# A change to a kernel

A Trainium2 kernel in Tile. Each change is traced through the code before it is run; then its result is given, and at the end why.

## The inputs

From the reference program:

~~~python
D_MODEL = 2048
BATCH = 1
SEQ = 256
DEPTH = 1
HEAD_DIM = 128
N_ATTN_HEADS = 8
ATTN_WIDTH = N_ATTN_HEADS * HEAD_DIM
CONV_CHANNELS = D_MODEL - ATTN_WIDTH
CONV_GROUPS = 8
MIX_WIDTH = ATTN_WIDTH + CONV_CHANNELS
IN_COLS = 3 * ATTN_WIDTH + 2 * CONV_CHANNELS
MOBA_BLOCK = 256
MOBA_TOPK = 3
Q_CHUNK = 64
CONV_WIDTH = 31
D_FF = 4 * D_MODEL
RMS_EPS = 1e-6
LN_EPS = 1e-5
kernel_name = 'hybrid_moba_conformer_layer'
_drawn_inputs = setup_inputs
def setup_inputs(seed: int = 0) -> dict:
    key = jax.random.key(seed)
    ks = jax.random.split(key, 14)
    f32 = jnp.float32
    def nrm(k, shape, scale):
        return jax.random.normal(k, shape, f32) * scale
    def gain(k, shape):
        return 1.0 + 0.02 * jax.random.normal(k, shape, f32)
    return {
        'x': nrm(ks[0], (BATCH, SEQ, D_MODEL), 1.0),
        'g_mix_pre': gain(ks[1], (DEPTH, D_MODEL)),
        'w_in': nrm(ks[2], (DEPTH, D_MODEL, IN_COLS), D_MODEL ** -0.5),
        'b_glu': nrm(ks[3], (DEPTH, 2 * CONV_CHANNELS), 0.02),
        'w_dw': nrm(ks[4], (DEPTH, CONV_WIDTH, CONV_CHANNELS), CONV_WIDTH ** -0.5),
        'b_dw': nrm(ks[5], (DEPTH, CONV_CHANNELS), 0.02),
        'ln_conv_g': gain(ks[6], (DEPTH, CONV_CHANNELS)),
        'ln_conv_b': nrm(ks[7], (DEPTH, CONV_CHANNELS), 0.02),
        'w_out': nrm(ks[8], (DEPTH, MIX_WIDTH, D_MODEL), MIX_WIDTH ** -0.5),
        'g_mix_post': gain(ks[9], (DEPTH, D_MODEL)),
        'g_ffn_pre': gain(ks[10], (DEPTH, D_MODEL)),
        'w_ff1': nrm(ks[11], (DEPTH, D_MODEL, D_FF), D_MODEL ** -0.5),
        'w_ff2': nrm(ks[12], (DEPTH, D_FF, D_MODEL), D_FF ** -0.5),
        'g_ffn_post': gain(ks[13], (DEPTH, D_MODEL)),
    }
def setup_inputs(seed=0):
    import zlib
    import numpy as np
    out = dict(_drawn_inputs(seed))
    spreads = {}
    factors = {'g_mix_pre': 3.007,
     'b_glu': 3.7,
     'ln_conv_g': 12.554,
     'ln_conv_b': 13.633,
     'g_mix_post': 3.733,
     'g_ffn_pre': 13.565,
     'g_ffn_post': 17.232,
     'b_dw': 5.899}
    for name, (base, spread) in spreads.items():
        noise = np.random.default_rng([zlib.crc32(name.encode()), seed]).standard_normal(out[name].shape)
        drawn = base * np.exp(spread * noise) if base else spread * noise
        out[name] = __import__('jax').numpy.asarray(drawn.astype(out[name].dtype))
    for name, factor in factors.items():
        out[name] = (out[name] * factor).astype(out[name].dtype)
    return out
~~~

## The kernel

This version passes the check below.

~~~python
from collections import deque
from contextlib import ExitStack
from functools import partial
import concourse.bass as bass
import concourse.tile as tile
from concourse import mybir
from concourse.masks import make_identity
from concourse._compat import with_exitstack
F32 = mybir.dt.float32
F32R = mybir.dt.float32r
BF16 = mybir.dt.bfloat16
AF = mybir.ActivationFunctionType
ALU = mybir.AluOpType
AX = mybir.AxisListType
P = 128
S = 256
NT = S // P
D = 2048
KD = D // P
AW = 1024
NH = 8
HD = 128
CC = 1024
GC = CC // P
CW = 31
PAD = CW - 1
FF = 8192
G = 512
CH = 1024
RMS_EPS = 1e-6
LN_EPS = 1e-5
MASKED = -1e36
@with_exitstack
def tile_hybrid_layer(
    ctx: ExitStack,
    tc: tile.TileContext,
    x: bass.AP,
    xt: bass.AP,
    vecs: bass.AP,
    weights: bass.AP,
    g_mix_post: bass.AP,
    g_ffn_post: bass.AP,
    out: bass.AP,
):
    nc = tc.nc
    x2, out2 = x[0], out[0]
    const = ctx.enter_context(tc.tile_pool(name="const", bufs=1))
    wpool = ctx.enter_context(tc.tile_pool(name="wpool", bufs=1))
    apool = ctx.enter_context(tc.tile_pool(name="apool", bufs=1))
    stat = ctx.enter_context(tc.tile_pool(name="stat", bufs=2))
    pmain = ctx.enter_context(tc.tile_pool(name="pmain", bufs=2, space=bass.MemoryType.PSUM))
    paux = ctx.enter_context(tc.tile_pool(name="paux", bufs=4, space=bass.MemoryType.PSUM))
    ones = const.tile([P, P], F32, name="ones")
    nc.vector.memset(ones, 1.0)
    eps4 = const.tile([P, 1], F32, name="eps4")
    nc.vector.memset(eps4, 4.0 * RMS_EPS)
    warm = const.tile([P, 1], F32, name="warm")
    nc.scalar.activation(warm, eps4, AF.Sigmoid)
    ph2 = None
    def aux(name):
        return paux.tile([P, G], F32, tag="aux", name=name)
    for _ in range(WARM):
        nc.tensor.matmul(aux("warm")[:, :P], ones, ones, start=True, stop=True)
    def acc():
        return pmain.tile([P, 2, G], F32, tag="mm", name="mm")
    due = {}
    fillers = deque()
    rate, credit = [RATE[0]], [0]
    clock = [0]
    def later(n, fn, *args):
        due.setdefault(clock[0] + n, deque()).append((fn, args))
    def tick():
        clock[0] += 1
        for fn, args in due.pop(clock[0], ()):
            fn(*args)
        credit[0] = min(credit[0] + rate[0], len(fillers))
        while credit[0] >= 1:
            credit[0] -= 1
            fillers.popleft()()
    low_engines = [(nc.vector,)]
    chunks = [0]
    words = [0]
    def load_raw(nk, width):
        n = nk * width
        chunk, at = divmod(words[0], CH)
        words[0] += n
        raw = wpool.tile([P, CH], F32, tag="raw", name="raw", bufs=RAW_BUFS)
        tc.keep_in_program_order(nc.sync.dma_start(raw[:, :n], weights[chunk, :, at:at + n]))
        return raw[:, :n]
    def load_w(nk, width):
        n = nk * width
        def view(t):
            return t[:, :n].rearrange("p (k c) -> p k c", k=nk)
        raw = load_raw(nk, width)
        hi = wpool.tile([P, CH], F32R, tag="whi", name="whi", bufs=SPLIT_BUFS)
        lo = wpool.tile([P, CH], F32R, tag="wlo", name="wlo", bufs=SPLIT_BUFS)
        nc.scalar.activation(hi[:, :n], raw, AF.Copy)
        chunks[0] += 1
        low_engines[0][chunks[0] % len(low_engines[0])].tensor_sub(lo[:, :n], raw, hi[:, :n].bitcast(F32))
        return view(hi), view(lo)
    def mm_rows(ps, a, ak, t, wh, wl, nk, first, last, pin=False):
        tok = slice(t * P, (t + 1) * P)
        for j in range(nk):
            h, l = a[:, ak + j, 0, tok], a[:, ak + j, 1, tok]
            m = nc.tensor.matmul(ps, h, wh[:, j, :], start=first and j == 0, stop=False)
            if pin and j == 0:
                tc.keep_in_program_order(m)
            nc.tensor.matmul(ps, h, wl[:, j, :], start=False, stop=False)
            nc.tensor.matmul(ps, l, wh[:, j, :], start=False, stop=last and j == nk - 1)
    def group_rows(a, ak0, nk, stagger=0, on_first=None, during=(), on_half=None):
        ps = acc()
        pt = [ps[:, t, :] for t in range(NT)]
        if on_half:
            pt[1] = [aux("half")[:, :S] for _ in range(2)]
        elif stagger:
            pt[1] = acc()[:, 1, :]
        def second(half, ak, wh, wl, first, last):
            cs = slice(half * S, (half + 1) * S)
            mm_rows(pt[1][half], a, ak, 1, wh[:, :, cs], wl[:, :, cs], 2, first, last)
        held = []
        for k in range(0, nk, 2):
            wh, wl = load_w(2, G)
            first, last = k == 0, k == nk - 2
            mm_rows(pt[0], a, ak0 + k, 0, wh, wl, 2, first, last)
            if k >= nk - 2 * stagger:
                held.append((ak0 + k, wh, wl, first, last))
            elif on_half:
                for half in range(2):
                    second(half, ak0 + k, wh, wl, first, last)
            else:
                mm_rows(pt[1], a, ak0 + k, 1, wh, wl, 2, first, last)
            if not (last and held):
                tick()
        if held:
            on_first(pt[0])
        if on_half:
            for half in range(2):
                for args in held:
                    second(half, *args)
                on_half(half, pt[1][half])
        elif held:
            for n, (ak, wh, wl, first, last) in enumerate(held):
                mm_rows(pt[1], a, ak, 1, wh, wl, 2, first, last, pin=True)
                if n < len(during):
                    during[n]()
                tick()
        return pt[1] if stagger else ps
    def mm_cols(ps, a, ak, wh, wl, nk, first, last, tok=slice(0, S), low=True, pin=False):
        for j in range(nk):
            st, en = first and j == 0, last and j == nk - 1
            def with_high(b):
                o = ps[:, b, :].rearrange("p (h s) -> p h s", h=2)
                m = nc.tensor.matmul(o[:, :, tok], wh[:, j, b * P:(b + 1) * P], a[:, ak + j, :, tok],
                                     start=st, stop=en)
                if pin and j == 0 and b == 0:
                    tc.keep_in_program_order(m)
            def with_low(b):
                if low:
                    nc.tensor.matmul(ps[:, b, :S], wl[:, j, b * P:(b + 1) * P], a[:, ak + j, 0, :],
                                     start=False, stop=False)
            for fn in ((with_low, with_high) if en else (with_high, with_low)):
                fn(0)
                fn(1)
    def group_cols(a):
        ps = acc()
        for c in range(KD // 4):
            mm_cols(ps, a, 4 * c, *load_w(4, 2 * P), 4, c == 0, c == KD // 4 - 1)
            tick()
        return ps
    def mm_words(ps, a, ak, nk, first, last):
        w = load_raw(nk, 2 * P).rearrange("p (k c) -> p k c", k=nk)
        for j in range(nk):
            for b in range(2):
                nc.tensor.matmul(ps[:, b, :S], w[:, j, b * P:(b + 1) * P], a[:, ak + j, :],
                                 start=first and j == 0, stop=last and j == nk - 1)
    def group_words(a):
        ps = acc()
        for c in range(KD // 4):
            mm_words(ps, a, 4 * c, 4, c == 0, c == KD // 4 - 1)
            tick()
        return ps[:, :, :S]
    def first_cols(a, during, done):
        ps, held = (acc(), acc()), []
        per = KD // 4
        for n in range(2 * per):
            g, c = divmod(n, per)
            args = (ps[g], a, 4 * c, *load_w(4, 2 * P), 4, c == 0, c == per - 1)
            if n < len(during):
                mm_cols(*args[:-1], False, tok=slice(0, P), low=False)
                during[n]()
                held.append(args)
            if n < len(during) - 1:
                continue
            for args in (held if n < len(during) else (args,)):
                if n < len(during):
                    mm_cols(*args[:-2], False, args[-1], tok=slice(P, S), pin=True)
                else:
                    mm_cols(*args)
                if args[0] is ps[0] and args[-1]:
                    done(ps[0])
                tick()
        return ps[1]
    def merged(pool, ps, z=None, scale=1.0):
        tb = pool.tile([P, 2, S], F32, tag="tb", name="tb", bufs=2)
        nc.scalar.activation(tb, ps[:, :, S:], AF.Copy, scale=scale)
        if z is None:
            z = pool.tile([P, 2, S], F32, tag="z", name="z", bufs=4 if pool is ph2 else 2)
        nc.vector.scalar_tensor_tensor(z, ps[:, :, :S], scale, tb, op0=ALU.mult, op1=ALU.add)
        return z
    def over(a, n):
        return a[:, None, :].to_broadcast([P, n, S])
    def rsqrt_row(ss, prev4, name):
        v4 = stat.tile([P, 1], F32, name=f"v4_{name}")
        nc.vector.tensor_scalar(v4, ss, -4.0 / D, prev4, op0=ALU.mult, op1=ALU.subtract)
        y = stat.tile([P, 1], F32, name=f"y_{name}")
        nc.scalar.activation(y, ss, AF.Sqrt, scale=4.0 / D, bias=prev4)
        nc.vector.reciprocal(y, y)
        t = stat.tile([P, 1], F32, name=f"t_{name}")
        nc.vector.tensor_scalar(t, v4, y, y, op0=ALU.mult, op1=ALU.mult)
        r = stat.tile([P, 1], F32, name=f"r_{name}")
        nc.vector.tensor_scalar(r, t, 3.0, y, op0=ALU.add, op1=ALU.mult)
        return r
    def sums_before(cols, n, name):
        s = stat.tile([P, 1], F32, name=f"sb_{name}")
        nc.vector.reduce_sum(s, cols[:, :n], axis=AX.X)
        p4 = stat.tile([P, 1], F32, name=f"p4_{name}")
        nc.vector.tensor_scalar(p4, s, 4.0 / D, 4.0 * RMS_EPS, op0=ALU.mult, op1=ALU.add)
        return p4
    def square_sum(dst, src):
        junk = stat.tile([P, G], BF16, name="junk", bufs=1)
        nc.scalar.activation(junk[:, :src.shape[-1]], src, AF.Square, accum_out=dst)
    def token_rows(rs, dst):
        p = aux("prow")
        for t in range(NT):
            nc.tensor.transpose(p[:, t * P:(t + 1) * P], rs[t].to_broadcast([P, P]), ident)
        nc.vector.tensor_copy(dst, p[:, :S])
    cols = const.tile([P, NVEC], F32, name="cols")
    ident = const.tile([P, P], F32, name="ident")
    make_identity(nc, ident)
    def col(name, j):
        return cols[:, VEC_AT[name] + j:VEC_AT[name] + j + 1]
    def tap_col(g, k):
        return col("taps", g * CW + k)
    last_hi = [None]
    def high(dst, kb, src, gain, tok):
        last_hi[0] = nc.scalar.activation(dst[:, kb, 0, tok], src, AF.Copy, scale=gain)
    def low(dst, kb, src, gain, tok):
        nc.vector.scalar_tensor_tensor(dst[:, kb, 1, tok], src, gain,
                                       dst[:, kb, 0, tok].bitcast(F32),
                                       op0=ALU.mult, op1=ALU.subtract)
    xa = apool.tile([P, KD, 2, S], F32R, tag="a", name="xa")
    p1 = ExitStack()
    ph1 = p1.enter_context(tc.tile_pool(name="ph1", bufs=1))
    xg = ph1.tile([P, KD, S], F32, tag="ma", name="xg")
    def x_piece(k0, nk):
        at, to = KD + k0 * S if k0 else 0, KD + (k0 + nk) * S
        tc.keep_in_program_order(nc.sync.dma_start(xraw[:, at:to], xt[:, at:to]))
        v = xraw[:, to - nk * S:to].rearrange("p (k s) -> p k s", k=nk)
        for j in range(nk):
            nc.vector.tensor_scalar_mul(xg[:, k0 + j, :], v[:, j, :], xraw[:, k0 + j:k0 + j + 1])
        sq = ph1.tile([P, 4, S], F32, tag=("v", "pT")[k0 // 4 % 2], name="xsq", bufs=2)
        nc.gpsimd.tensor_mul(sq[:, :nk, :], v, v)
        n = nk
        while n > 1:
            n //= 2
            nc.gpsimd.tensor_add(sq[:, :n, :], sq[:, :n, :], sq[:, n:2 * n, :])
        if k0:
            nc.gpsimd.tensor_add(totx, totx, sq[:, 0, :])
        else:
            nc.gpsimd.tensor_copy(totx, sq[:, 0, :])
    Rx = const.tile([P, S], F32, name="Rx")
    r_x = []
    def lnt(name):
        return ph1.tile([P, S], F32, tag="lnt", name=name, bufs=4)
    totx = lnt("totx")
    def x_columns():
        p = aux("pss")
        for t in range(NT):
            nc.tensor.matmul(p[:, t:t + 1], totx[:, t * P:(t + 1) * P], ones[:, :1], start=True, stop=True)
        for t in range(NT):
            ss = stat.tile([P, 1], F32, name="ssx")
            nc.vector.tensor_copy(ss, p[:, t:t + 1])
            r_x.append(rsqrt_row(ss, eps4, f"x{t}"))
    dist = const.tile([P, 3 * P], F32, name="dist")
    def distances():
        for n, at in ((1, 0), (2, P)):
            tc.keep_in_program_order(
                nc.gpsimd.iota(dist[:, at:at + n * P], pattern=[[1, n * P]], base=-at,
                               channel_multiplier=-1, allow_small_or_imprecise_dtypes=True))
        dmask = ph1.tile([P, 3 * P], F32, tag="sc", name="dmask", bufs=2)
        nc.gpsimd.tensor_scalar(dmask, dist, 0.0, MASKED, op0=ALU.is_gt, op1=ALU.mult)
        nc.gpsimd.tensor_add(dist, dist, dmask)
    def first_groups():
        ps = (acc(), acc())
        z = [ph1.tile([P, 2, S], F32, tag="z", name="z", bufs=2) for _ in range(2)]
        k = 0
        for nk in FIRST:
            x_piece(k, nk)
            for g in range(2):
                mm_words(ps[g], xg, k, nk, k == 0, k + nk == KD)
                tick()
                if k + nk == KD:
                    nc.scalar.activation(z[g], ps[g][:, :, :S], AF.Copy)
            k += nk
        return z
    def split(dst, kb, n, src):
        hi = dst[:, kb:kb + n, 0, :]
        nc.scalar.activation(hi, src, AF.Copy)
        nc.vector.tensor_sub(dst[:, kb:kb + n, 1, :], src, hi.bitcast(F32))
    def split_x():
        token_rows(r_x, Rx)
        for k in range(0, KD, 4):
            xn = ph1.tile([P, 4, S], F32, tag="v", name="xn", bufs=2)
            nc.vector.tensor_mul(xn, xg[:, k:k + 4, :], over(Rx, 4))
            split(xa, k, 4, xn)
    def tap_work(g):
        yp = []
        def first():
            yp.append(aux("yp").rearrange("p (b s) -> p b s", b=2))
            for b in range(2):
                nc.scalar.activation(yp[0][:, b, :], hpad[:, g + b, :S], AF.Identity,
                                     scale=tap_col(g + b, 0), bias=col("bdw", g + b))
        def tap(b, k):
            nc.vector.scalar_tensor_tensor(yp[0][:, b, :], hpad[:, g + b, k:k + S], tap_col(g + b, k),
                                           yp[0][:, b, :], op0=ALU.mult, op1=ALU.add)
        def done():
            nc.scalar.activation(y[:, g:g + 2, :], yp[0], AF.Copy)
        fillers.insert(max(0, len(fillers) - AHEAD), first)
        fillers.extend(partial(tap, b, k) for b in range(2) for k in range(1, CW))
        fillers.append(done)
    def gate_out(z, g):
        sig = ph1.tile([P, 2, S], F32, tag="sig", name="sig")
        for b in range(2):
            nc.scalar.activation(sig[:, b, :], z[:, b, :], AF.Sigmoid, bias=col("bglu", GC + g + b))
        return sig
    def value_out(z, g, sig):
        for b in range(2):
            nc.vector.scalar_tensor_tensor(hpad[:, g + b, PAD:], z[:, b, :], col("bglu", g + b),
                                           sig[:, b, :], op0=ALU.add, op1=ALU.mult)
        tap_work(g)
    def glu(zg, zv, g):
        for z in (zg, zv):
            nc.gpsimd.tensor_mul(z, z, over(Rx, 2))
        value_out(zv, g, gate_out(zg, g))
    xraw = apool.tile([P, GC * (2 * S + PAD)], F32, tag="yx", name="xraw")
    zg, zv = first_groups()
    tc.keep_in_program_order(nc.sync.dma_start(cols, vecs))
    x_columns()
    later(1, split_x)
    distances()
    yx = apool.tile([P, GC * (2 * S + PAD)], F32, tag="yx", name="yx")
    hpad = yx[:, :GC * (S + PAD)].rearrange("p (g s) -> p g s", g=GC)
    y = yx[:, GC * (S + PAD):].rearrange("p (g s) -> p g s", g=GC)
    nc.gpsimd.memset(hpad[:, :, :PAD], 0.0)
    later(4, glu, zg, zv, 0)
    ps = group_words(xg)
    z = ph1.tile([P, 2, S], F32, tag="z", name="z", bufs=2)
    nc.vector.tensor_mul(z, ps, over(Rx, 2))
    low_engines[0], rate[0] = (nc.gpsimd,), RATE[1]
    for i in range(1, 4):
        sig = gate_out(z if i == 1 else merged(ph1, group_cols(xa)), 2 * i)
        value_out(merged(ph1, group_cols(xa)), 2 * i, sig)
    low_engines[0], rate[0] = (nc.vector, nc.gpsimd, nc.gpsimd), RATE[2]
    def head_cols(ps, scale, tag):
        return merged(ph1, ps, ph1.tile([P, 2, S], F32, tag=tag, name=tag), scale)
    def scores(pair, qT, kT, pT):
        sc = ph1.tile([P, 2, 3 * P], F32, tag="sc", name="sc", bufs=2)
        mx = stat.tile([P, 2, 2], F32, name="mx")
        sm = stat.tile([P, 2, 2], F32, name="sm")
        for h in range(2):
            p = aux("psc")
            nc.tensor.matmul(p[:, :P], qT[:, h, :P], kT[:, h, :P], start=True, stop=True)
            nc.tensor.matmul(p[:, P:3 * P], qT[:, h, P:], kT[:, h, :], start=True, stop=True)
            slope = 2.0 ** (-8.0 * (2 * pair + h + 1) / NH)
            nc.vector.scalar_tensor_tensor(sc[:, h, :], dist, slope, p[:, :3 * P],
                                           op0=ALU.mult, op1=ALU.add)
        nc.vector.reduce_max(mx[:, :, 0], sc[:, :, :P], axis=AX.X)
        nc.vector.reduce_max(mx[:, :, 1], sc[:, :, P:], axis=AX.X)
        nc.vector.tensor_scalar_mul(mx, mx, -1.0)
        parts = [(h, t, sc[:, h, :P] if t == 0 else sc[:, h, P:]) for h in range(2) for t in range(NT)]
        for h, t, s in parts:
            nc.scalar.activation(s, s, AF.Exp, bias=mx[:, h, t:t + 1], accum_out=sm[:, h, t:t + 1])
        nc.vector.reciprocal(sm, sm)
        for h, t, s in parts:
            nc.scalar.activation(s, s, AF.Copy, scale=sm[:, h, t:t + 1])
        later(3, weights_t, sc, pT)
    def weights_t(sc, pT):
        for h in range(2):
            p = aux("ppt")
            for j in range(3):
                nc.tensor.transpose(p[:, j * P:(j + 1) * P], sc[:, h, j * P:(j + 1) * P], ident)
            nc.scalar.activation(pT[:, h, :], p[:, :3 * P], AF.Copy)
    def values(half, pTs, v):
        for b in range(2):
            p = aux("pav").rearrange("p (j s) -> p j s", j=2)
            for j in range(2):
                h = 2 * b + j
                hs = slice(h * HD, (h + 1) * HD)
                nc.tensor.matmul(p[:, j, :], v[:, 0, hs], pTs[b][:, j, :2 * P], start=True, stop=False)
                nc.tensor.matmul(p[:, j, P:], v[:, 1, hs], pTs[b][:, j, 2 * P:], start=False, stop=True)
            split(ma, 4 * half + 2 * b, 2, p)
    def channel_mean(src, name):
        tot = lnt(f"tot_{name}")
        nc.vector.reduce_sum(tot, src.rearrange("p g s -> p s g"), axis=AX.X)
        p = aux(f"pm_{name}")
        nc.tensor.matmul(p[:, :S], ones, tot, start=True, stop=True)
        return p[:, :S]
    ysq = hpad[:, :, :S]
    def ln_1():
        mu = lnt("mu")
        nc.vector.tensor_scalar_mul(mu, channel_mean(y, "mu"), 1.0 / CC)
        nc.vector.tensor_sub(y, y, over(mu, GC))
        nc.scalar.activation(ysq, y, AF.Square)
    def ln_2():
        var = channel_mean(ysq, "var")
        v1 = lnt("v1")
        nc.vector.tensor_scalar(v1, var, 1.0 / CC, LN_EPS, op0=ALU.mult, op1=ALU.add)
        rs = lnt("rs")
        nc.scalar.activation(rs, v1, AF.Sqrt)
        nc.vector.reciprocal(rs, rs)
        tn = lnt("tn")
        nc.vector.tensor_mul(tn, rs, rs)
        nc.vector.tensor_mul(tn, tn, v1)
        nc.vector.tensor_scalar(tn, tn, -0.5, 1.5, op0=ALU.mult, op1=ALU.add)
        nc.vector.tensor_mul(rs, rs, tn)
        nc.vector.tensor_mul(y, y, over(rs, GC))
        for g in range(GC):
            last = nc.scalar.activation(ysq[:, g, :], y[:, g, :], AF.Silu,
                                        bias=col("lnb", g), scale=col("lng", g))
        with tc.issue_after(last.ins):
            nc.scalar.activation(warm, eps4, AF.Sqrt)
        for b in range(4):
            split(ma, GC + 2 * b, 2, ysq[:, 2 * b:2 * b + 2, :])
    def ln_when_ready():
        if fillers:
            later(1, ln_when_ready)
        else:
            low_engines[0] = (nc.vector,)
            ln_1()
            later(4, ln_2)
    ma = ph1.tile([P, KD, 2, S], F32R, tag="ma", name="ma")
    for half in range(2):
        pTs = []
        for b in range(2):
            qT = head_cols(group_cols(xa), HD ** -0.5, "qT")
            kT = head_cols(group_cols(xa), 1.0, "kT")
            pT = ph1.tile([P, 2, 3 * P], F32, tag="pT", name="pT", bufs=2)
            pTs.append(pT)
            later(3, scores, 2 * half + b, qT, kT, pT)
        if half:
            later(1, ln_when_ready)
        ps = group_rows(xa, 0, KD)
        v = ph1.tile([P, NT, G], F32, tag="v", name="v", bufs=2)
        nc.scalar.activation(v, ps, AF.Copy)
        later(1, values, half, pTs, v)
    gains = [ph1.tile([P, G], F32, tag=tag, name="gains") for tag in ("qT", "kT", "sig")]
    gains.append(ph1.tile([P, G], F32, tag="z", name="gains", bufs=2))
    for n in range(4):
        nc.gpsimd.dma_start(gains[n], g_mix_post[:, n * G:(n + 1) * G].to_broadcast([P, G]))
    part = []
    for c in range(3):
        ps = group_rows(ma, 0, NH)
        pc = ph1.tile([P, NT, G], F32, tag="v" if c < 2 else "pT", name="part", bufs=2)
        nc.scalar.activation(pc, ps, AF.Copy)
        part.append(pc)
    mg = ph1.tile([P, NT, G], F32, tag="pT", name="mg", bufs=2)
    xs = apool.tile([P, NT, D], F32, tag="yx", name="xs")
    nc.gpsimd.dma_start(xs, x2.rearrange("(t p) d -> p t d", p=P))
    ssq = [stat.tile([P, 4], F32, name=f"ssq{t}") for t in range(NT)]
    for c in range(3):
        ps = group_rows(ma, NH, GC)
        pc = part[c]
        nc.vector.tensor_add(pc, ps, pc)
        for t in range(NT):
            square_sum(ssq[t][:, c:c + 1], pc[:, t, :])
            nc.gpsimd.tensor_mul(pc[:, t, :], pc[:, t, :], gains[c])
    part.append(mg)
    p4m = [None] * NT
    ha = apool.tile([P, KD, 2, S], F32R, tag="a", name="ha")
    r_f = [None] * NT
    def mix_scale(t, ps):
        square_sum(ssq[t][:, 3:4], ps)
        r = rsqrt_row(ssq[t][:, 3:4], p4m[t], f"m{t}")
        for c in range(3):
            hidden(t, r, c)
        tc.keep_in_program_order(nc.vector.tensor_mul(mg[:, t, :], ps, gains[3]))
        hidden(t, r, 3)
    def hidden(t, r, c):
        hs = xs[:, t, c * G:(c + 1) * G]
        nc.vector.scalar_tensor_tensor(hs, part[c][:, t, :], r, hs, op0=ALU.mult, op1=ALU.add)
    def hidden_t(t, c):
        tok = slice(t * P, (t + 1) * P)
        pt = aux("pt")
        blocks = [(kb, pt[:, j * P:(j + 1) * P], col("gffn", kb))
                  for j, kb in enumerate(range(4 * c, 4 * c + 4))]
        for kb, src, gain in blocks:
            nc.tensor.transpose(src, xs[:, t, kb * P:(kb + 1) * P], ident)
        for kb, src, gain in blocks:
            high(ha, kb, src, gain, tok)
        for kb, src, gain in blocks:
            low(ha, kb, src, gain, tok)
    def hidden_scale(t):
        ss = stat.tile([P, 4], F32, name="ssh")
        with tc.issue_after(last_hi[0].ins):
            for c in range(4):
                square_sum(ss[:, c:c + 1], xs[:, t, c * G:(c + 1) * G])
        tot = stat.tile([P, 1], F32, name="toth")
        nc.vector.reduce_sum(tot, ss, axis=AX.X)
        r_f[t] = rsqrt_row(tot, eps4, f"h{t}")
    def before_last():
        for t in range(NT):
            p4m[t] = sums_before(ssq[t], 3, f"m{t}")
    later(2, before_last)
    def turned(t, *cs):
        return lambda: [hidden_t(t, c) for c in cs]
    ps1 = group_rows(ma, 0, KD, stagger=HOLD, on_first=lambda ps: mix_scale(0, ps),
                     during=[turned(0, *cs) for cs in TURN_FIRST])
    with tc.high_priority():
        mix_scale(1, ps1)
    Rf = const.tile([P, S], F32, name="Rf")
    NQ = 4
    QF = FF // NQ
    KQ = QF // P
    ssf = [stat.tile([P, 5], F32, name=f"ssf{t}") for t in range(NT)]
    p4f = [None] * NT
    def relu_squared(z, ua, kb):
        t = ph2.tile([P, 2, S], F32, name="rl", bufs=2)
        nc.vector.scalar_tensor_tensor(t, z, 0.0, over(Rf, 2), op0=ALU.max, op1=ALU.mult)
        nc.scalar.activation(ua[:, kb:kb + 2, 0, :], t, AF.Square)
        nc.gpsimd.tensor_mul(t, t, t)
        nc.vector.tensor_sub(ua[:, kb:kb + 2, 1, :], t, ua[:, kb:kb + 2, 0, :].bitcast(F32))
    low_engines[0] = (nc.gpsimd,)
    clock_1 = clock[0]
    later(5, hidden_scale, 0)
    later(6, hidden_scale, 1)
    later(8, token_rows, r_f, Rf)
    ps_first = []
    def first_done(ps):
        nonlocal ph2, gbc_ffn, fp
        p1.close()
        ph2 = ctx.enter_context(tc.tile_pool(name="ph2", bufs=1))
        gbc_ffn = ph2.tile([P, D], F32, name="gbc_ffn")
        nc.gpsimd.dma_start(gbc_ffn, g_ffn_post.to_broadcast([P, D]))
        fp = ph2.tile([P, NT, D], F32, name="fp")
        ps_first.append(merged(ph2, ps))
    gbc_ffn = fp = None
    ps_b = first_cols(ha, [turned(1, *cs) for cs in TURN_SECOND], first_done)
    ps_first.append(merged(ph2, ps_b))
    low_engines[0] = (nc.vector,)
    def out_part(t, ps, at, n, i):
        fc = fp[:, t, at:at + n]
        nc.vector.tensor_add(fc, ps, fc)
        square_sum(ssf[t][:, i:i + 1], fc)
        nc.gpsimd.tensor_mul(fc, fc, gbc_ffn[:, at:at + n])
    def out_scale(t, i):
        r = rsqrt_row(ssf[t][:, i:i + 1], p4f[t], f"f{t}")
        for a, b in OUT:
            cs = slice(a, b)
            nc.vector.scalar_tensor_tensor(fp[:, t, cs], fp[:, t, cs], r, xs[:, t, cs],
                                           op0=ALU.mult, op1=ALU.add)
            nc.sync.dma_start(out2[t * P:(t + 1) * P, cs], fp[:, t, cs])
    def before_out(t, n):
        p4f[t] = sums_before(ssf[t], n, f"f{t}")
    def out_first(ps):
        out_part(0, ps, 3 * G, G, 3)
        out_scale(0, 3)
    def out_half(half, ps):
        out_part(1, ps, 3 * G + half * S, S, 3 + half)
        if half:
            out_scale(1, 4)
        else:
            before_out(1, 4)
    for q in range(NQ):
        ua = ph2.tile([P, KQ, 2, S], F32R, tag="ua", name="ua")
        for c in range(QF // (2 * P)):
            if q or c > 2:
                relu_squared(merged(ph2, group_cols(ha)), ua, 2 * c)
                continue
            z = ps_first[c] if c < 2 else merged(ph2, group_cols(ha))
            later(max(1, clock_1 + AFTER_SCALE[c] - clock[0]), relu_squared, z, ua, 2 * c)
        for c in range(4):
            end = q == NQ - 1
            fc = fp[:, :, c * G:(c + 1) * G]
            if end and c == 3:
                later(1, before_out, 0, 3)
                group_rows(ua, 0, KQ, stagger=HOLD, on_first=out_first, on_half=out_half)
                continue
            ps = group_rows(ua, 0, KQ)
            if q == 0:
                nc.scalar.activation(fc, ps, AF.Copy)
                continue
            nc.vector.tensor_add(fc, ps, fc)
            if end:
                for t in range(NT):
                    square_sum(ssf[t][:, c:c + 1], fc[:, t, :])
                    nc.gpsimd.tensor_mul(fc[:, t, :], fc[:, t, :], gbc_ffn[:, c * G:(c + 1) * G])
WARM = 6
RAW_BUFS = 4
SPLIT_BUFS = 7
FIRST = (1, 1, 2, 2, 2, 2, 2, 2, 2)
RATE = (2, 5, 3)
AHEAD = 8
HOLD = 6
TURN_FIRST = ((), (0,), (1,), (2,), (3,))
TURN_SECOND = ((), (), (), (0,), (1,), (2, 3))
AFTER_SCALE = (9, 10, 13)
OUT = ((0, 256), (256, 512), (512, 1024), (1024, 1536), (1536, 1792), (1792, 2048))
_VECS = (("gffn", KD), ("bglu", 2 * GC), ("bdw", GC), ("lng", GC), ("lnb", GC),
         ("taps", GC * CW))
VEC_AT = {n: sum(c for _, c in _VECS[:i]) for i, (n, _) in enumerate(_VECS)}
NVEC = sum(c for _, c in _VECS)
def _layout(i):
    import numpy as np
    def block(w, k0, nk, c0, width):
        n = CH // width
        b = w[k0 * P:(k0 + nk) * P, c0:c0 + width].reshape(nk // n, n, P, width)
        return b.transpose(0, 2, 1, 3).reshape(nk // n, P, CH)
    w_in, w_out, w_ff1, w_ff2 = (np.asarray(i[n])[0] for n in ("w_in", "w_out", "w_ff1", "w_ff2"))
    W = 2 * P
    b = []
    cs = [slice(3 * AW + s * CC, 3 * AW + s * CC + W) for s in (1, 0)]
    at, first = 0, []
    for nk in FIRST:
        for c in cs:
            rows = w_in[at * P:(at + nk) * P, c].reshape(nk, P, W)
            first.append(rows.transpose(1, 0, 2).reshape(P, nk * W))
        at += nk
    b.append(np.concatenate(first, axis=1).reshape(P, -1, CH).transpose(1, 0, 2))
    for g in range(1, 4):
        b += [block(w_in, 0, KD, 3 * AW + CC + g * W, W), block(w_in, 0, KD, 3 * AW + g * W, W)]
    for h in range(2):
        for p in range(2):
            b += [block(w_in, 0, KD, s * AW + h * G + p * W, W) for s in range(2)]
        b.append(block(w_in, 0, KD, 2 * AW + h * G, G))
    b += [block(w_out, k0, NH, c * G, G) for k0 in (0, NH) for c in range(3)]
    b.append(block(w_out, 0, KD, 3 * G, G))
    for q in range(4):
        b += [block(w_ff1, 0, KD, q * D + c * W, W) for c in range(D // W)]
        b += [block(w_ff2, q * KD, KD, c * G, G) for c in range(4)]
    def columns(v):
        return np.asarray(v).reshape(-1, P).T
    taps = np.asarray(i["w_dw"])[0].reshape(CW, GC, P).transpose(2, 1, 0).reshape(P, GC * CW)
    vecs = [columns(i[n]) for n in ("g_ffn_pre", "b_glu", "b_dw", "ln_conv_g", "ln_conv_b")]
    x = np.asarray(i["x"])
    return {
        "x": x,
        "xt": np.concatenate([columns(i["g_mix_pre"]),
                              x[0].T.reshape(KD, P, S).transpose(1, 0, 2).reshape(P, KD * S)], axis=1),
        "vecs": np.concatenate(vecs + [taps], axis=1),
        "weights": np.concatenate(b),
        "g_mix_post": np.asarray(i["g_mix_post"]),
        "g_ffn_post": np.asarray(i["g_ffn_post"]),
    }
def kernel(**inputs):
    import numpy as _np
    import concourse.bacc as _bacc
    import concourse.tile as _tile
    from concourse import mybir as _mybir
    from concourse.bass_utils import run_bass_kernel_spmd as _run
    nc = _bacc.Bacc("TRN2", target_bir_lowering=False, num_devices=1)
    arrays, args = {}, []
    for name, a in _layout(inputs).items():
        a = _np.ascontiguousarray(a)
        arrays[f"in_{name}_dram"] = a
        args.append(nc.dram_tensor(f"in_{name}_dram", a.shape, _mybir.dt.from_np(a.dtype),
                                   kind="ExternalInput").ap())
    args.append(nc.dram_tensor("out_0_dram", (1, S, D), F32, kind="ExternalOutput").ap())
    with _tile.TileContext(nc, schedule_with_timeline_sim=True) as tc:
        tile_hybrid_layer(tc, *args)
    r = _run(nc, [arrays], core_ids=[0])
    return r.results[0]["out_0_dram"]
~~~

## The check

Each version is built for the chip and then run in the instruction-level simulator with its race detector on. The run must end, and the outputs must be finite and agree with the reference within bounds. A version can fail by a data race, a semaphore race, a deadlock, NaN or inf, wrong values, a read of memory that it has not written, or a refusal by the build. The simulator fills memory that was never written with NaN and refuses most reads of bytes that still belong to an earlier tile. Tile gives a tile its slot at its first write; tiles of one tag take their slots in the order in which the code first writes them, while other ready work may be reordered; a deadlock over slots is found when the kernel is built.

## Change 1, to the kernel above

~~~diff
--- before.py
+++ after.py
@@ -204,7 +204,7 @@
         tb = pool.tile([P, 2, S], F32, tag="tb", name="tb", bufs=2)
         nc.scalar.activation(tb, ps[:, :, S:], AF.Copy, scale=scale)
         if z is None:
-            z = pool.tile([P, 2, S], F32, tag="z", name="z", bufs=4 if pool is ph2 else 2)
+            z = pool.tile([P, 2, S], F32, tag="z", name="z", bufs=4 if pool is ph2 else 3)
         nc.vector.scalar_tensor_tensor(z, ps[:, :, :S], scale, tb, op0=ALU.mult, op1=ALU.add)
         return z
     def over(a, n):
@@ -234,6 +234,7 @@
         for t in range(NT):
             nc.tensor.transpose(p[:, t * P:(t + 1) * P], rs[t].to_broadcast([P, P]), ident)
         nc.vector.tensor_copy(dst, p[:, :S])
+        return p[:, :S]
     cols = const.tile([P, NVEC], F32, name="cols")
     ident = const.tile([P, P], F32, name="ident")
     make_identity(nc, ident)
@@ -292,7 +293,7 @@
         nc.gpsimd.tensor_add(dist, dist, dmask)
     def first_groups():
         ps = (acc(), acc())
-        z = [ph1.tile([P, 2, S], F32, tag="z", name="z", bufs=2) for _ in range(2)]
+        z = [ph1.tile([P, 2, S], F32, tag="z", name="z", bufs=3) for _ in range(2)]
         k = 0
         for nk in FIRST:
             x_piece(k, nk)
@@ -308,11 +309,11 @@
         nc.scalar.activation(hi, src, AF.Copy)
         nc.vector.tensor_sub(dst[:, kb:kb + n, 1, :], src, hi.bitcast(F32))
     def split_x():
-        token_rows(r_x, Rx)
-        for k in range(0, KD, 4):
-            xn = ph1.tile([P, 4, S], F32, tag="v", name="xn", bufs=2)
-            nc.vector.tensor_mul(xn, xg[:, k:k + 4, :], over(Rx, 4))
-            split(xa, k, 4, xn)
+        R = token_rows(r_x, Rx)
+        for k in range(0, KD, 2):
+            xn = aux("xn").rearrange("p (k s) -> p k s", k=2)
+            nc.vector.tensor_mul(xn, xg[:, k:k + 2, :], over(R, 2))
+            split(xa, k, 2, xn)
     def tap_work(g):
         yp = []
         def first():
@@ -329,7 +330,7 @@
         fillers.extend(partial(tap, b, k) for b in range(2) for k in range(1, CW))
         fillers.append(done)
     def gate_out(z, g):
-        sig = ph1.tile([P, 2, S], F32, tag="sig", name="sig")
+        sig = aux("sig").rearrange("p (b s) -> p b s", b=2)
         for b in range(2):
             nc.scalar.activation(sig[:, b, :], z[:, b, :], AF.Sigmoid, bias=col("bglu", GC + g + b))
         return sig
@@ -352,15 +353,15 @@
     hpad = yx[:, :GC * (S + PAD)].rearrange("p (g s) -> p g s", g=GC)
     y = yx[:, GC * (S + PAD):].rearrange("p (g s) -> p g s", g=GC)
     nc.gpsimd.memset(hpad[:, :, :PAD], 0.0)
-    later(4, glu, zg, zv, 0)
+    later(GATE_AT, glu, zg, zv, 0)
     ps = group_words(xg)
-    z = ph1.tile([P, 2, S], F32, tag="z", name="z", bufs=2)
+    z = ph1.tile([P, 2, S], F32, tag="z", name="z", bufs=3)
     nc.vector.tensor_mul(z, ps, over(Rx, 2))
     low_engines[0], rate[0] = (nc.gpsimd,), RATE[1]
     for i in range(1, 4):
         sig = gate_out(z if i == 1 else merged(ph1, group_cols(xa)), 2 * i)
         value_out(merged(ph1, group_cols(xa)), 2 * i, sig)
-    low_engines[0], rate[0] = (nc.vector, nc.gpsimd, nc.gpsimd), RATE[2]
+    low_engines[0], rate[0] = (nc.vector, nc.gpsimd, nc.gpsimd, nc.gpsimd), RATE[2]
     def head_cols(ps, scale, tag):
         return merged(ph1, ps, ph1.tile([P, 2, S], F32, tag=tag, name=tag), scale)
     def scores(pair, qT, kT, pT):
@@ -401,7 +402,9 @@
             split(ma, 4 * half + 2 * b, 2, p)
     def channel_mean(src, name):
         tot = lnt(f"tot_{name}")
-        nc.vector.reduce_sum(tot, src.rearrange("p g s -> p s g"), axis=AX.X)
+        nc.vector.tensor_add(ysq[:, :4, :], src[:, :4, :], src[:, 4:, :])
+        nc.vector.tensor_add(ysq[:, :2, :], ysq[:, :2, :], ysq[:, 2:4, :])
+        nc.vector.tensor_add(tot, ysq[:, 0, :], ysq[:, 1, :])
         p = aux(f"pm_{name}")
         nc.tensor.matmul(p[:, :S], ones, tot, start=True, stop=True)
         return p[:, :S]
@@ -431,13 +434,12 @@
             nc.scalar.activation(warm, eps4, AF.Sqrt)
         for b in range(4):
             split(ma, GC + 2 * b, 2, ysq[:, 2 * b:2 * b + 2, :])
-    def ln_when_ready():
-        if fillers:
-            later(1, ln_when_ready)
-        else:
-            low_engines[0] = (nc.vector,)
-            ln_1()
-            later(4, ln_2)
+    def normalise():
+        print("normalise at", clock[0])
+        low_engines[0] = (nc.vector,)
+        later(1, ln_1)
+        later(5, ln_2)
+    fillers.append(normalise)
     ma = ph1.tile([P, KD, 2, S], F32R, tag="ma", name="ma")
     for half in range(2):
         pTs = []
@@ -447,16 +449,15 @@
             pT = ph1.tile([P, 2, 3 * P], F32, tag="pT", name="pT", bufs=2)
             pTs.append(pT)
             later(3, scores, 2 * half + b, qT, kT, pT)
-        if half:
-            later(1, ln_when_ready)
         ps = group_rows(xa, 0, KD)
         v = ph1.tile([P, NT, G], F32, tag="v", name="v", bufs=2)
         nc.scalar.activation(v, ps, AF.Copy)
         later(1, values, half, pTs, v)
-    gains = [ph1.tile([P, G], F32, tag=tag, name="gains") for tag in ("qT", "kT", "sig")]
-    gains.append(ph1.tile([P, G], F32, tag="z", name="gains", bufs=2))
+    gains = [ph1.tile([P, G], F32, tag=tag, name="gains") for tag in ("qT", "kT")]
+    gains += [ph1.tile([P, G], F32, tag="z", name="gains", bufs=3) for _ in range(2)]
     for n in range(4):
         nc.gpsimd.dma_start(gains[n], g_mix_post[:, n * G:(n + 1) * G].to_broadcast([P, G]))
+    print("w_out", clock[0]); assert not fillers
     part = []
     for c in range(3):
         ps = group_rows(ma, 0, NH)
@@ -598,7 +599,8 @@
 RAW_BUFS = 4
 SPLIT_BUFS = 7
 FIRST = (1, 1, 2, 2, 2, 2, 2, 2, 2)
-RATE = (2, 5, 3)
+RATE = (2, 5, 4)
+GATE_AT = 5
 AHEAD = 8
 HOLD = 6
 TURN_FIRST = ((), (0,), (1,), (2,), (3,))
~~~

### Trace

1. The diff, hunk by hunk.
- `merged`: tag "z" in ph1 goes from 2 to 3 bufs.
- `token_rows` returns `p[:, :S]`, the PSUM tile "prow".
- `first_groups`: z with bufs=3.
- `split_x`: eight pairs through aux PSUM tiles "xn", reading R from PSUM; tag "v" is no longer used there.
- `gate_out`: sig is an aux tile (one bank) instead of SBUF tag "sig".
- `glu` is delayed by GATE_AT=5 instead of 4; the third z has bufs=3.
- `low_engines` gets four entries.
- `channel_mean` uses adds with scratch `ysq`.
- `ln_when_ready` becomes `normalise`, the last filler; ln_1 comes at +1 and ln_2 at +5.
- gains take qT, kT, z, z; there are prints and an assert; RATE[2] is 4.

2. Space. Tag "sig" held one [P,2,256] F32 buffer, 2048 bytes per partition, and it is gone. Tag "z" gains one such buffer, 2048 bytes. Net change in ph1 is 0 bytes. In PSUM, pmain takes 2 × 2 banks and paux 4 × 1, which makes 8 as before. Every ph1 use of "z" now says 3: `merged` gives 3 while `ph2` is None, and the other sites are edited. Space holds.

3. Operands of `split_x`. `aux("xn").rearrange("p (k s) -> p k s", k=2)` is [P,2,256], 2048 bytes, one bank. `tensor_mul(xn, xg[:, k:k+2, :], over(R, 2))` on VectorE has one SBUF input, one PSUM input and an fp32 PSUM output. Would two PSUM inputs arise? The Trainium skill's PSUM page says a second PSUM tensor input reads as zeros, so this matters. Here xg is SBUF. In `split`, `tensor_sub(dst, src, hi.bitcast(F32))` has src in PSUM and hi in xa, SBUF. Only one each. k runs 0,2,...,14 and covers all 16 blocks of xa. R is an AP instead of a tile; `over` applies `[:, None, :]`, an ordinary index that inserts a dimension.

4. Operands around sig. ScalarE writes fp32 into the aux bank. `value_out` computes (z + col) * sig with z SBUF and sig PSUM: one PSUM input again. GpSimd touches z and Rx in `glu`, both SBUF, never sig or R. `token_rows` still copies to Rx, so `glu` and the z product have their source.

5. Ticks. FIRST has 9 entries × 2 groups, so the clock is 18 after `first_groups`. `split_x` is due at 19. `group_words` makes ticks 19 to 22. `glu` is now due at 18+5=23, the first tick of the value group for i=1. Is hpad block 0 needed earlier? Its taps are queued by `tap_work` inside `glu`, so nothing reads it first.

6. Tag "z" order of first writes: zg, zv, z (i=1), then merged z. zg and zv are still live until tick 23, so z takes the third slot. The fourth z is written after tick 26, by which point the code has already issued `glu`, the last user of zg and zv. With 2 bufs this would be tight; `bufs=3` closes it. Later, gate z is read before the value z is written, so at most two live. The gains take two z slots after all of those, and no further ph1 z follows.

7. Aux slots, four of them. In `split_x`: R plus successive xn, each finished before later ones need its slot in code order. Does any point hold four with a fifth to come? At tick 23: sig of i=1, sig of i=0, then yp of g=0, so three. For i=2 and 3: one sig over the value group, plus at most two yp because `first` is inserted 8 before the end. That is three. After the loop, psc, ppt, pav and the channel-mean tile are brief, beside at most two yp. No cycle: every fifth first write waits on accesses that come earlier in the code.

8. Filler count. Each `tap_work` adds 1+60+1=62. Tick 23: 62−5=57; after tick 26: 42. i=1 adds to give 104. Eight ticks at 5 leave 64, plus 62 gives 126. Eight more leave 86, plus 62 gives 148, plus `normalise` gives 149. Rate 4: half 0 has 16+8=24 ticks, 96 fillers, leaving 53. In half 1, thirteen ticks take 52, and tick 14 has `credit` = min(4,1)=1 and runs `normalise`. The list is then empty, so `assert not fillers` holds. The last `done` precedes `normalise`, so y is complete for all 8 groups.

9. ln_1 comes at tick 15 of half 1 and ln_2 at tick 19. `later` inside a filler adds to clock+1, which is not the tick being drained, so nothing is lost. ln_2 writes ma blocks 8 to 15; ma was defined before the loop, and the readers of those blocks start in `group_rows(ma, NH, GC)`. The ma slot was xg's; xg's last readers, `split_x` and `group_words`, are issued long before. Scores for pair 3 also fall at tick 19, after ln_2 in the list; they share only aux tiles, not ysq or y.

10. `channel_mean` scratch. ysq is `hpad[:, :, :S]`. Is hpad still wanted by taps when ln_1 overwrites it? All 240 taps and the four `first` reads precede `normalise`, and they are in the same tile yx, so the write after read is tracked. For "mu": ysq[0:4]=y[0:4]+y[4:8], ysq[0:2]+=ysq[2:4], then tot=ysq[0]+ysq[1], the sum of 8 groups. y is untouched, and ysq is then fully rewritten by Square. For "var": src is ysq, reduced in place with output exactly on its first input and the second input disjoint; Silu rewrites all eight groups later. Could the output overlapping an input disturb a perf mode? The VectorE page of the Trainium skill puts `tensor_tensor` on at most 2×_1P, with 16-bit data, so fp32 runs 1× in order. Values agree up to rounding order.

11. lnt, 4 bufs: totx, tot_mu, mu, tot_var, v1, rs, tn, unchanged order. At tn the live ones are v1, rs and tn.

12. Tag "v": xsq, then v, v, part, part. "pT": xsq, pT ×4, part, mg. Removing xn only drops entries. qT and kT gains follow the tick-19 scores in code, their last readers.

13. `low_engines` with three gpsimd entries subtracts SBUF tiles only. `normalise` sets it to vector earlier, which shifts load but no data. The chip's bank rule: the Tile dependencies serialise ACT, DVE and PE on one bank, and two live tiles never share one.

14. Weighing. No certain fault appears. The riskiest new access is ysq used as scratch over hpad, closed by `fillers.append(normalise)` standing behind every tap; next is the fourth sig/yp/xn use of aux, with a count of three at most. The forecast is that the version passes.

Verdict before the run: it passes the check (chance of passing: 90 in 100).

### Result

The version passed the check.

## Why change 1 passed

A near version deadlocked:

~~~text
DeadlockException: Deadlock detected!
Tile xs_2607 (needed by I-2608, InstDMACopy from kernel.py::469) is waiting for a slot of tag 'yx' of pool 'apool' (bufs=1); all of that tag's slots are held by yx_302.
Tile z_381 (needed by I-382, InstTensorTensor from kernel.py::359) is waiting for a slot of tag 'z' (without tag= or offset=, a tile's tag is its name) of pool 'ph1' (bufs=2); all of that tag's slots are held by z_108, z_109.
Tile mm_510 (needed by I-517, InstMatmult from kernel.py::153) is waiting for a slot of tag 'mm' (without tag= or offset=, a tile's tag is its name) of pool 'pmain' (bufs=2); all of that tag's slots are held by mm_304, mm_386.
[cut]
~~~

From that version to this one:

~~~diff
--- before.py
+++ after.py
@@ -205,5 +205,5 @@
         nc.scalar.activation(tb, ps[:, :, S:], AF.Copy, scale=scale)
         if z is None:
-            z = pool.tile([P, 2, S], F32, tag="z", name="z", bufs=4 if pool is ph2 else 2)
+            z = pool.tile([P, 2, S], F32, tag="z", name="z", bufs=4 if pool is ph2 else 3)
         nc.vector.scalar_tensor_tensor(z, ps[:, :, :S], scale, tb, op0=ALU.mult, op1=ALU.add)
         return z
@@ -294,5 +294,5 @@
     def first_groups():
         ps = (acc(), acc())
-        z = [ph1.tile([P, 2, S], F32, tag="z", name="z", bufs=2) for _ in range(2)]
+        z = [ph1.tile([P, 2, S], F32, tag="z", name="z", bufs=3) for _ in range(2)]
         k = 0
         for nk in FIRST:
@@ -356,5 +356,5 @@
     later(GATE_AT, glu, zg, zv, 0)
     ps = group_words(xg)
-    z = ph1.tile([P, 2, S], F32, tag="z", name="z", bufs=2)
+    z = ph1.tile([P, 2, S], F32, tag="z", name="z", bufs=3)
     nc.vector.tensor_mul(z, ps, over(Rx, 2))
     low_engines[0], rate[0] = (nc.gpsimd,), RATE[1]
@@ -454,6 +454,6 @@
         nc.scalar.activation(v, ps, AF.Copy)
         later(1, values, half, pTs, v)
-    gains = [ph1.tile([P, G], F32, tag=tag, name="gains") for tag in ("qT", "kT", "sig")]
-    gains.append(ph1.tile([P, G], F32, tag="z", name="gains", bufs=2))
+    gains = [ph1.tile([P, G], F32, tag=tag, name="gains") for tag in ("qT", "kT")]
+    gains += [ph1.tile([P, G], F32, tag="z", name="gains", bufs=3) for _ in range(2)]
     for n in range(4):
         nc.gpsimd.dma_start(gains[n], g_mix_post[:, n * G:(n + 1) * G].to_broadcast([P, G]))
~~~

The place most likely to break is the third tile of tag "z". `FIRST` gives 18 ticks and `group_words` ticks 19 to 22, so `later(GATE_AT, glu, zg, zv, 0)` with `GATE_AT = 5` issues `glu` at 23. That is after `nc.vector.tensor_mul(z, ps, over(Rx, 2))` and after the i=1 `gate_out(z ...)`. At 4 ticks, as in the kernel before, `glu` preceded both.

The near version has `bufs=2`. Its message says z_381 waits while z_108 and z_109, likely zg and zv, hold both slots. Only `glu` ends their use. Its `sig` is likely blocked: tiles of one tag are first written in code order, and the aux `sig` of i=1, which needs z_381, stands before it. The printed part of the message does not name an aux wait. mm_510 fits as a consequence: mm_304, likely the `group_words` accumulator, cannot be drained, nor can mm_386, likely the i=1 value group.

With `bufs=3` z takes a free slot, `gate_out` of i=1 runs, then `glu`, and the old slots come free for the fourth z, written after tick 26. The rule comes from the stated slot order and the message. The extra 2048 bytes replace the dropped "sig" buffer.

The trace in hindsight. The forecast was right. Step 6 decided it: it put three z tiles live before `glu` and named `bufs=3`. Its "With 2 bufs this would be tight" is false: by the near run, 2 bufs deadlocks. It also left out that the `sig` of i=1 precedes the `sig` of `glu` in the aux order, which likely makes the wait a cycle. Step 14, "The riskiest new access is ysq used as scratch", ranks wrongly; the z slot was the riskier place. Recounted and correct: 62 fillers per `tap_work`, 149 in the list once `normalise` is added, 53 after half 0, `normalise` at tick 14 of half 1. The pass settles the aux and slot doubts and the `assert not fillers`; bank safety on a chip is not run.

To carry over. When a delayed call is moved past another tile's first write, count the slots of its tag at that write, and check whether the delayed call, which frees them, needs a tile of another tag that is queued behind the waiting one.
